# A change to a kernel

A Trainium2 kernel in Tile. Each change is traced through the code before it is run; then its result is given, and at the end why.

## The inputs

From the reference program:

~~~python
D_MODEL = 2048
BATCH = 1
SEQ = 256
DEPTH = 1
GRID_W = 64
CTX_LEN = 256
RWKV_HEADS = 16
RWKV_HEAD_DIM = 64
RWKV_DIM = RWKV_HEADS * RWKV_HEAD_DIM
DECAY_LORA = 96
AAA_LORA = 96
GATE_LORA = 256
RWKV_COLS = 3 * RWKV_DIM + 2 * DECAY_LORA + 2 * AAA_LORA + GATE_LORA
DIFF_HEADS = 8
DIFF_QK_DIM = 64
DIFF_V_DIM = 2 * DIFF_QK_DIM
DIFF_DIM = DIFF_HEADS * DIFF_V_DIM
DIFF_QK_COLS = DIFF_HEADS * 2 * DIFF_QK_DIM
DIFF_COLS = 2 * DIFF_QK_COLS + DIFF_DIM
DIFF_SCALE = DIFF_QK_DIM ** -0.5
ROPE_THETA = 10000.0
Q_BLOCK = 128
GATE_COLS = 2 * D_MODEL
N_IN = RWKV_COLS + DIFF_COLS + GATE_COLS
N_GROUPS = 4
EXPERTS_PER_GROUP = 8
N_EXPERTS = N_GROUPS * EXPERTS_PER_GROUP
TOP_K = 2
D_EXPERT = 512
MOE_BLOCK = 128
NORM_EPS = 1e-6
SUBLN_EPS = 1e-5
LNX_EPS = 64e-5
kernel_name = "hybrid_rwkv7_diffattn_hmoe_dit"
_first_inputs = setup_inputs
_narrow_inputs = setup_inputs
~~~

The reference program's inputs, by name, type and shape:

~~~text
x: float32 [1, 256, 2048]
c: float32 [1, 2048]
ctx: float32 [1, 256, 2048]
c_ctx: float32 [2048]
ada_w: float32 [1, 2048, 12288]
ada_b: float32 [1, 12288]
norm1_g: float32 [1, 2048]
norm2_g: float32 [1, 2048]
w_in: float32 [1, 2048, 10880]
shift_mu: float32 [1, 3712]
rwkv_w0: float32 [1, 2, 1024]
rwkv_w2: float32 [1, 2, 96, 1024]
rwkv_a0: float32 [1, 2, 1024]
rwkv_a2: float32 [1, 2, 96, 1024]
rwkv_g2: float32 [1, 256, 1024]
rwkv_k_k: float32 [1, 1024]
rwkv_k_a: float32 [1, 1024]
rwkv_r_k: float32 [1, 16, 64]
rwkv_lnx_g: float32 [1, 1024]
rwkv_lnx_b: float32 [1, 1024]
qn_g: float32 [1, 64]
kn_g: float32 [1, 64]
diff_lambda: float32 [1, 4, 64]
subln_g: float32 [1, 128]
w_pa: float32 [1, 1024, 2048]
w_pb: float32 [1, 1024, 2048]
w_out: float32 [1, 2048, 2048]
router_g_w: float32 [1, 2048, 4]
router_g_b: float32 [1, 4]
router_e_w: float32 [1, 2048, 32]
router_e_b: float32 [1, 32]
exp_w1: float32 [1, 32, 2048, 512]
exp_w3: float32 [1, 32, 2048, 512]
exp_w2: float32 [1, 32, 512, 2048]
~~~

## The kernel

This version passes the check below. Parts that the changes do not touch are left out, as marked.

~~~python
import math
from contextlib import ExitStack
import numpy as np
import concourse.bass as bass
import concourse.tile as tile
from concourse import mybir
F32 = mybir.dt.float32
F32R = mybir.dt.float32r
I32 = mybir.dt.int32
AF = mybir.ActivationFunctionType
ALU = mybir.AluOpType
AX = mybir.AxisListType
PSUM = bass.MemoryType.PSUM
DRAM = bass.MemoryType.DRAM
P = 128
D = 2048
KT = 16
T = 256
TT = 512
O_DIFF = 3712
O_GATE = 6784
C = 64
H2 = (slice(0, 64), slice(64, 128))
NC = 8
E = 32
# ... lines 26 to 37 left out
PP = {}
# ... lines 39 to 43 left out
NPP = _o
# ... lines 45 to 74 left out
def rope_tables():
# ... lines 76 to 78 left out
    cs, sn = np.cos(ang), np.sin(ang)
    cs = np.stack([cs, cs], 2).reshape(T, 64)
    sn = np.stack([-sn, sn], 2).reshape(T, 64)
    t = [x.reshape(2, P, 64).transpose(1, 0, 2).reshape(P, 128) for x in (cs, sn)]
    return np.ascontiguousarray(np.concatenate(t, 1).astype(np.float32))
def pack_params(a):
# ... lines 85 to 94 left out
    o, _ = PP["mul"]
# ... lines 96 to 125 left out
    at, o = {}, 0
    for x in p:
        at[x] = o
# ... lines 129 to 152 left out
class Body:
    def __init__(self, tc, I, out, dbg=None, stop=None):
        self.tc, self.nc, self.I, self.out = tc, tc.nc, I, out
# ... lines 156 to 170 left out
    def run(self):
        nc, I = self.nc, self.I
        self.K = {}
        cp = self.pool("const")
        self.consts(cp, 0, NC0)
        self.ident = self.K["ident"]
# ... lines 177 to 194 left out
    def mixer(self, es):
        nc, I = self.nc, self.I
# ... lines 197 to 200 left out
        self.cp = self.pool("mconst", es=esm)
        self.pp = self.cp.tile([P, NPP], F32, name="pp")
# ... lines 203 to 211 left out
        with ExitStack() as es1:
# ... lines 213 to 235 left out
            with ExitStack() as es2:
                self.rw = self.pool("rw", es=es2)
                st = self.interleave(self.feats(0), 1.234)
# ... lines 239 to 251 left out
    def plan(self):
        win = "w_in"
        S = []
# ... lines 255 to 272 left out
        A = tm(1024, xc, self.dk, 3)
# ... lines 274 to 296 left out
        self.steps, self.done, self.at, self.credit, self.low = S, set(), None, 0.0, None
# ... lines 298 to 311 left out
        raw, parts, at = [], [], 0
        self.free, used = [None] * RAW0, []
        for src, split, fn, _ in self.steps:
# ... lines 315 to 350 left out
    def step(self):
# ... lines 352 to 361 left out
        self.at = None
# ... lines 363 to 382 left out
    def fm_steps(self, w, kt, col, M, names, finish, begin=None):
# ... lines 384 to 452 left out
    def after(self, m, last):
        self.tc.add_manual_dep(m.ins, last.ins.name, mybir.DependencyInfo(mybir.DependencyClass.NoSync,
                                                                          mybir.DependencyReason.DATA), reason="order")
# ... lines 456 to 484 left out
    def ada_rest(self):
        nc, I = self.nc, self.I
        steps = []
        for s in range(8):
            bank = []
            c0 = 4096 + s * 1024
            def fn(raw, k, h, bank=bank, c0=c0, s=s):
                end = k == KT - 1 and h == 1
                if k == 0 and h == 0:
                    bank.append(self.psd.tile([P, 256], F32, tag="ada", name="ada"))
                    if s < ADAV:
                        bank.append(self.sh.tile([P, 4, 256], F32, tag="ada", name="ada"))
# ... lines 497 to 503 left out
                for j in range(4 * end) if s < ADAV else (2 * h, 2 * h + 1):
                    js = slice(32 * j, 32 * j + 32)
                    if s < ADAV:
                        nc.tensor.matmul(b[js, :], self.K["ones"][:, 0:32], bank[1][:, j, :], start=True, stop=True,
                                         tile_position=(0, 32 * j))
# ... lines 509 to 512 left out
                if end:
# ... lines 514 to 518 left out
                    if s // 2 == 1:
                        pt = self.ps.tile([P, 512], F32, tag="ps", name="pt")
# ... lines 521 to 532 left out
    def ada_first(self, c, w):
        n = 1024 // w
        steps = []
        for s in range(2):
            bank = []
            def fn(raw, k0, s=s, bank=bank):
                if k0 == 0:
                    bank.append(self.ps.tile([P, 512], F32, tag="ps", name="ada")[:, 0:w])
                for k in range(k0, k0 + n):
                    j = slice(k % 4 * 32, k % 4 * 32 + 32)
                    self.nc.tensor.matmul(bank[0][j, :], self.cs[:, k, :], raw[:, k - k0, :], start=(k < 4), stop=(k >= KT - 4),
                                          tile_position=(0, j.start))
# ... lines 545 to 552 left out
    def startup(self):
        nc, I, V, cp, sp = self.nc, self.I, self.V, self.cp, self.sp
# ... lines 555 to 558 left out
        self.cs = cs = cp.tile([P, KT, 32], F32, name="cs")
# ... lines 560 to 573 left out
    def tokens(self):
        nc = self.nc
        for k in range(KT):
            pt = self.psa.tile([P, 512], F32, tag="acc", name="pt")
            for i in range(4):
                nc.tensor.transpose(pt[:, i * P:(i + 1) * P], self.xt[:, i, k * P:(k + 1) * P], self.ident)
            if k % 2:
                nc.vector.tensor_copy(self.xn[:, k, :], pt)
            else:
                nc.scalar.copy(self.xn[:, k, :], pt)
        self.free += [self.xt[:, i, j:j + 1024] for i in range(4) for j in range(0, D, 1024)]
    def modulate(self, k0, n, s, bank):
        nc, V, xn = self.nc, self.V, self.xn
        row = self.sp.tile([P, 512], F32, tag="row", name="row", bufs=2)[:, 0:n * P]
        nc.scalar.copy(row, bank)
        pt = self.ps.tile([P, 512], F32, tag="ps", name="pt")[:, 0:n * P]
        for q in range(n):
            nc.tensor.transpose(pt[:, q * P:(q + 1) * P], row[:, q * P:(q + 1) * P], self.ident)
        ks = slice(k0, k0 + n)
        m = self.ms[:, s, ks, :]
        nc.vector.tensor_reduce(m, pt.rearrange("p (q j r) -> p q r j", q=n, j=4)[:, :, 0:2, :], AX.X, ALU.add)
        bias = V["adab"][:, s * KT + k0:s * KT + k0 + n].unsqueeze(2).to_broadcast([P, n, 2])
# ... lines 596 to 599 left out
        nc.vector.tensor_tensor(m, m, V["g1"][:, ks].unsqueeze(2).to_broadcast([P, n, 2]), ALU.mult)
# ... lines 601 to 616 left out
    def merge_steps(self, f, b):
        nc = self.nc
        g = []
        def begin():
            for j in range(2):
                g.append([])
                for c in range(b, 2):
                    t = self.mp.tile([P, T], F32, tag=f"g{c}", name=f"g{c}", bufs=2)
                    nc.sync.dma_start(t, self.gate[c * KT + f + j])
                    g[j].append(t)
# ... lines 627 to 635 left out
        return self.fm_steps(("w_pa", "w_pb")[b], 8, f * P, P, "rd"[b], finish, begin)
# ... lines 637 to 639 left out
        nc, I = self.nc, self.I
# ... lines 641 to 659 left out
    def wout_steps(self):
        nc = self.nc
        S = []
        rb = [None]
        blocks = [(0, 512), (512, 512), (1024, 512), (1536, 256), (1792, 256)]
        for n, (c0, wd) in enumerate(blocks):
            ns = slice(c0, c0 + wd)
            acc, g = [], []
            kn, end = 1024 // wd * KC // 4, n == len(blocks) - 1
            def fn(k0, hi, lo, n=n, ns=ns, acc=acc, g=g, wd=wd, kn=kn, end=end):
                if k0 == 0:
                    acc.extend(self.psa.tile([P, 512], F32, tag="acc", name="acc")[:, 0:wd] for _ in range(2))
                    g.extend(self.mq.tile([P, 512], F32, tag=t, name=t)[:, 0:wd] for t in ("gt1", "sc2", "g2"))
                    for t, row in zip(g, (self.mod[0:1, ns], self.mod[2:3, ns], self.I["norm2_g"][:, ns])):
                        nc.sync.dma_start(t, row.to_broadcast([P, wd]))
# ... lines 675 to 679 left out
                for i in range(2):
                    for k in range(k0, k0 + kn):
                        mh, ml = self.mixed(k)
                        for q, (a, b) in enumerate(((mh, hi), (mh, lo), (ml, hi))):
# ... lines 684 to 686 left out
                if n and k0 in (4, 8, 12):
                    next(rb[0])
                if k0 + kn == KT:
# ... lines 690 to 699 left out
                    else:
                        rb[0] = self.router_block(*blocks[n], last=n == len(blocks) - 2)
            S += [(self.part(x), True, lambda hi, lo, k0=x[1], fn=fn: fn(k0, hi, lo), 0.65 * KC) for x in wout_parts(c0, wd)]
        return S
    def router_inputs(self):
        nc, I, mp = self.nc, self.I, self.mq
# ... lines 706 to 709 left out
        nc.sync.dma_start(brt, I["br"].unsqueeze(1))
        self.pl = self.psl.tile([P, 512], F32, tag="pl", name="pl")
        pt = self.ps.tile([P, 512], F32, tag="ps", name="pt")
        for k in range(KT):
            nc.tensor.matmul(pt[0:36, 0:1], self.wr[:, k, :], self.sh2c[:, k:k + 1], start=(k == 0), stop=(k == KT - 1))
        lc = mp.tile([36, P], F32, name="lc")
        nc.vector.tensor_scalar(lc, self.K["ones"][0:36], pt[0:36, 0:1], brt, ALU.mult, ALU.add)
        nc.tensor.transpose(pt[:, 128:164], lc, self.ident[0:36, 0:36])
        self.lcs = mp.tile([P, 36], F32, name="lcs")
        nc.vector.tensor_copy(self.lcs, pt[:, 128:164])
    def router_block(self, c0, wd, last):
        nc = self.nc
        hts = []
        for k in range(0, wd, T):
            pt = self.ps.tile([P, 512], F32, tag="ps", name="pt")
            for j in range(2):
                for i in range(2):
                    nc.tensor.transpose(pt[:, (j * 2 + i) * P:(j * 2 + i + 1) * P],
                                        self.xa[:, i, c0 + k + j * P:c0 + k + (j + 1) * P], self.ident)
            hts.append(self.mq.tile([P, 2, T], F32, tag="ht", name="ht", bufs=2))
            nc.scalar.copy(hts[-1], pt.rearrange("p (k t) -> p k t", k=2))
        yield
        for k in range(wd // P):
            kt = c0 // P + k
            nc.tensor.matmul(self.pl[0:36, 0:T], self.wr[:, kt, :], hts[k // 2][:, k % 2, :], start=(kt == 0),
                             stop=(last and k == wd // P - 1))
        yield
        if last:
            lt = self.mq.tile([36, T], F32, name="lt")
            nc.scalar.copy(lt, self.pl[0:36, 0:T])
            self.pt = self.ps.tile([P, 512], F32, tag="ps", name="pt")
            for i in range(2):
                m = nc.tensor.matmul(self.pt[:, i * 36:i * 36 + 36], lt[:, i * P:i * P + P], self.ident[0:36, 0:36], start=(i == 0),
                                     stop=False)
                if i:
                    self.after(m, prev)
                prev = m
        yield
    def router_last(self, c0, wd):
        nc = self.nc
        for i in range(2):
            pt = self.ps.tile([P, 512], F32, tag="ps", name="pt")[:, 0:wd]
            for k in range(0, wd, P):
                nc.tensor.transpose(pt[:, k:k + P], self.xa[:, i, c0 + k:c0 + k + P], self.ident)
            ht = self.mq.tile([P, 512], F32, tag="ht", name="ht", bufs=2)[:, 0:wd]
            nc.scalar.copy(ht, pt)
            for k in range(0, wd, P):
                m = nc.tensor.matmul(self.pt[:, i * 36:i * 36 + 36], ht[:, k:k + P], self.wr[:, (c0 + k) // P, :], start=False,
                                     stop=(i == 1 and k == wd - P))
            if i:
                self.after(m, prev)
            prev = m
    def router_outputs(self):
# ... lines 763 to 768 left out
        for i in range(2):
            nc.vector.scalar_tensor_tensor(self.lg[:, i], self.pt[:, i * 36:i * 36 + 36], self.rs[:, i:i + 1], self.lcs,
                                           ALU.mult, ALU.add)
    def derived(self):
        nc, V, cp = self.nc, self.V, self.cp
        self.S = {}
        def der(name, src, mul, add):
            w = PP[src][1]
            t = cp.tile([P, w], F32, name="d_" + name)
            nc.vector.tensor_scalar(t, V[src], mul, add, ALU.mult, ALU.add)
            self.S[name] = t
        for m in ("mu", "mul", "mug"):
            der(m + "_h", m, 0.5, 0.0)
            der(m + "_1", m, -1.0, 1.0)
        der("w0n", "w0", -1.0, 0.0)
        der("a0n", "a0", -1.0, 0.0)
        der("ka1", "ka", -1.0, 1.0)
# ... lines 786 to 791 stand in the diff
    def sigmoid(self, src, dst, scale=-1.0, nbias=0.0, post=None):
        nc = self.nc
        n = dst.shape[0]
        nc.scalar.activation(dst, src, AF.Exp, scale=scale, bias=nbias)
        nc.vector.tensor_scalar_min(dst, dst, 1e30)
        nc.scalar.activation(dst, dst, AF.Ln, bias=self.B["one"][:n])
        nc.scalar.activation(dst, dst, AF.Exp, scale=-1.0, bias=0.0 if post is None else post[:n])
    def rsqrt(self, src, dst, scale, eps):
        nc = self.nc
# ... lines 801 to 813 left out
    def split(self, src, hi, lo, eng=None):
        self.nc.scalar.copy(hi, src)
        (eng or self.nc.vector).tensor_tensor(lo, src, f32(hi), ALU.subtract)
    def shift(self, acc, M, mu_h, mu_1, n):
        nc = self.nc
        pad = self.sh.tile([P, n, 258], F32, tag="pad", name="pad")
        nc.gpsimd.memset(pad[:M, :n, 0:1], 0.0)
        nc.gpsimd.memset(pad[:M, :n, 257:258], 0.0)
        src = acc[:M, :n * T].rearrange("p (s t) -> p s t", s=n)
        nc.scalar.copy(pad[:M, :n, 1:257], src)
        nb = self.sh.tile([P, n, T], F32, tag="nb", name="nb")
        nc.gpsimd.tensor_tensor(nb[:M, :n, :], pad[:M, :n, 0:256], pad[:M, :n, 2:258], ALU.add)
        out = self.sh.tile([P, n, T], F32, tag="own", name="own")
        nc.scalar.activation(out[:M, :n, :], src, AF.Copy, scale=mu_1)
        nc.vector.scalar_tensor_tensor(out[:M, :n, :], nb[:M, :n, :], mu_h, out[:M, :n, :], ALU.mult, ALU.add)
        return out
    def rwkv_all(self, st):
        nc, tail = self.nc, iter(())
        for q in range(4):
            for w in self.within(st[0]):
                yield w * (0.8408 if q < 3 else 0.0)
            yield from self.braid(self.within(st[1]), tail, q)
            nxt = yield from self.deltas(st, q)
            tail = self.tail(st, q)
            st = nxt
        yield "x"
# ... lines 840 to 845 stand in the diff
    def braid(self, a, b, q):
        live = [a, b]
        while live:
            for g in list(live):
                w = next(g, None)
                if w is None:
                    live.remove(g)
                else:
                    yield w if isinstance(w, str) else w * (0.77 if q < 3 else 1.2705) * (1.0 if len(live) == 1 else 0.5)
    def feat(self, hp):
        nc, I, S, V, K = self.nc, self.I, self.S, self.V, self.K
        pst, tl = self.pst, self.rwt
        col = lambda a, i=hp: a[:, i:i + 1]
        c3 = lambda ap: ap.rearrange("p (c t) -> p c t", c=NC)
        fs = slice(hp * P, hp * P + P)
        o = hp % 2
        yield f"kvr{hp // 2}"
        t = {}
        for base, nm, n in ((8, "k", TT), (16, "v", TT), (0, "r", T)):
            t[nm] = tl(nm if n == T or nm == "k" else f"v{o}", [P, n])
            nc.sync.dma_start(t[nm], self.kvr[base + hp])
        r, k, v = t["r"], t["k"], t["v"]
        sq = tl("sq", [P, TT], tag="t1")
        nc.scalar.activation(sq, k, AF.Square, scale=col(V["kk"]))
        yield 1.5
        pk = pst("pk")
        nc.tensor.matmul(pk, K["bones"], sq, start=True, stop=True)
        yield 0.753
        kkn = tl("kkn", [P, TT])
        self.rsqrt(pk, kkn, 1.0, self.B["e12"])
# ... lines 876 to 882 stand in the diff
            lw = tl("lw", [96, TT], tag="lw")
            nc.sync.dma_start(w2, I["rwkv_w2"][0, d, :, fs])
            nc.sync.dma_start(a2, I["rwkv_a2"][0, d, :, fs])
            nc.sync.dma_start(lw, self.lora[d])
            yield 2.034
            pw = pst("pw")
            nc.tensor.matmul(pw, w2, lw, start=True, stop=True)
            yield 0.436
            la = tl("la", [96, TT], tag="lw")
# ... lines 892 to 896 left out
            self.sigmoid(pw, ld, nbias=col(S["w0n"], d * 8 + hp), post=self.B["mhalf"])
# ... lines 898 to 900 left out
            nc.vector.tensor_tensor_scan(along(cum), K["reset"], along(ld), 0.0, ALU.mult, ALU.add)
            a = tl("a", [P, TT], tag="t4")
            self.sigmoid(pa, a, nbias=col(S["a0n"], d * 8 + hp))
            yield 2.244
            cx = tl("cx", [P, NC, C + 1])
            edge = 0 if d == 0 else C
            nc.gpsimd.memset(cx[:, :, edge:edge + 1], 1.0)
            incl = cx[:, :, 1:C + 1] if d == 0 else cx[:, :, 0:C]
            excl = cx[:, :, 0:C] if d == 0 else cx[:, :, 1:C + 1]
            nc.scalar.activation(incl, c3(cum), AF.Exp, scale=-1.0)
            ic = tl("ic", [P, TT], tag="t3")
            nc.scalar.activation(ic, cum, AF.Exp)
            f = tl("f", [P, TT], tag="t5")
            nc.scalar.activation(f, a, AF.Identity, scale=col(V["ka"]), bias=col(S["ka1"]))
            yield 1.0
            if d == 0:
                nc.gpsimd.tensor_copy(fsum, f[:, T:])
            else:
# ... lines 919 to 938 stand in the diff
        yield 0.5
        pcf = pst("pcf")
        nc.tensor.matmul(pcf[:, 0:T], K["bones"], fsum, start=True, stop=True)
        nc.vector.tensor_tensor(bon, pcf[:, 0:T], v[:, T:], ALU.mult)
        st["bon"] = bon
        return st
    def within(self, st):
        nc, K = self.nc, self.K
        pst, tl = self.pst, self.rwt
        o, kq, pr = st["o"], st["kq"], st["pr"]
        st["A"] = A = self.rb.tile([P, 2, NC, 2, C], F32, tag=f"A{o}", name="A")
        st["M"] = M = self.rb.tile([P, 2, 4, 2, C], F32, tag=f"M{o}", name="M")
        if o == 0:
            self.dg16 = self.rb.tile([P, 2, 16, 32], F32, tag="s", name="diag")
        for d in range(2):
            n = "0" if d == 0 else str(1 + o)
# ... lines 955 to 961 stand in the diff
            pc = pst("pc")
            for c in range(4):
                nc.tensor.matmul(pc[:, c * P:(c + 1) * P], kq[d][:, c].rearrange("p a s -> p (a s)"), bd[:, c, :],
                                 start=True, stop=True)
            nc.vector.tensor_tensor(A[:, d, 0:4].rearrange("p c h t -> p (c h) t"), pc.rearrange("p (a t) -> p a t", t=C),
                                    mA.to_broadcast([P, 8, C]), ALU.mult)
            yield 0.5
            for c in range(4, NC, 2):
                px = pst("px")
                for i in range(2):
                    nc.tensor.matmul(px[:, i * T:(i + 1) * T].rearrange("p (a x) -> p a x", a=2),
                                     kq[d][:, c + i].rearrange("p a s -> p (a s)"), bd[:, c + i:c + i + 5:4, :],
                                     start=True, stop=True)
                p4 = px.rearrange("p (i a h t) -> p i a h t", i=2, a=2, t=C)
                m4 = [m.unsqueeze(1).to_broadcast([P, 2, 2, C]) for m in (mA, mM)]
                nc.vector.tensor_tensor(A[:, d, c:c + 2], p4[:, :, 0], m4[0], ALU.mult)
                nc.vector.tensor_tensor(M[:, d, c - 4:c - 2], p4[:, :, 1], m4[1], ALU.mult)
                yield 0.5
            for i in range(2):
                rs = self.rows(o, i)
                nc.scalar.copy(self.dg16[rs, d], A[rs, d, :, :, 32 * i:32 * i + 32].rearrange("p c h t -> p (c h) t"))
        st["kt"] = kt = self.rb.tile([P, 2 * NC, P], F32, tag=f"kt{o}", name="kt")
        for d in range(2):
            for h4 in range(2):
                pq = pst("pq")
                for c in range(4):
                    nc.tensor.transpose(pq[:, c * P:(c + 1) * P], kq[d][:, h4 * 4 + c].rearrange("p a s -> p (a s)"),
                                        self.ident)
                c0 = d * NC + h4 * 4
                nc.scalar.copy(kt[:, c0:c0 + 4, :], pq.rearrange("p (c f) -> p c f", c=4))
                yield 0.3
    def values(self, st):
        nc, pst = self.nc, self.pst
        o, v, A = st["o"], st["v"], st["A"]
        vs, us = H2[o], H2[1 - o]
        st["vu"] = vu = self.rb.tile([P, 2 * NC, P], F32, tag=f"vu{o}", name="vu")
        for h4 in range(2):
            pv = pst("pv")
            for c in range(4):
                nc.tensor.matmul(pv[vs, c * P:(c + 1) * P], v[:, (h4 * 4 + c) * C:(h4 * 4 + c + 1) * C], self.ident,
                                 start=True, stop=True, tile_position=(0, o * 64))
            for d in range(2):
                c0 = d * NC + h4 * 4
                nc.scalar.copy(vu[vs, c0:c0 + 4, :], pv[vs, :].rearrange("p (c f) -> p c f", c=4))
            yield
        for d in range(2):
            for h4 in range(2):
                pb = pst("pb")
                c0 = d * NC + h4 * 4
                for c in range(4):
                    for h in range(2):
                        nc.tensor.matmul(pb[us, c * P + h * 64:c * P + h * 64 + 64], A[vs, d, h4 * 4 + c, h, :],
                                         vu[vs, c0 + c, H2[h]], start=True, stop=True,
                                         tile_position=(o * 64, (1 - o) * 64))
# ... lines 1016 to 1024 stand in the diff
        self.low = nc.gpsimd
        for n, w in enumerate(self.inverse([s["A"] for s in st])):
            if n % 2:
                next(side, None)
            yield w * (1.0 if q < 3 else 0.731)
        for _ in side:
            pass
        self.low = None
        fe, nxt = (self.feats(q + 1) if q < 3 else iter(())), [None]
        def ahead(n):
            for _ in range(n):
                try:
                    w = next(fe)
                except StopIteration as e:
                    if e.value is not None:
                        nxt[0] = e.value
# ... lines 1041 to 1117 stand in the diff
        nc.scalar.copy(self.y, py.rearrange("p (o t) -> p o t", o=2))
        yield 0.0
        return nxt[0]
    def tail(self, st, q):
        nc, I, V, K = self.nc, self.I, self.V, self.K
        pst, tl = self.pst, self.rwt
        y = self.y
        two = lambda ap: ap.rearrange("p (o t) -> p o t", o=2)
        g2 = tl("g2", [P, 2, T], tag="t2")
# ... lines 1127 to 1130 left out
        nc.tensor.matmul(two(pm), self.bmean, y, start=True, stop=True)
        yield 0.5 if q < 3 else 0.0285
        nc.vector.tensor_tensor(y, y, two(pm), ALU.subtract)
# ... lines 1134 to 1137 left out
        nc.tensor.matmul(two(pm2), self.bmean, ysq, start=True, stop=True)
        yield 0.5
        rs = tl("rs", [P, 2, T], tag="t4")
        self.rsqrt(two(pm2), rs, 1.0, self.B["lnx"])
        yield 0.5 if q < 3 else 0.595
        nc.vector.tensor_tensor(y, y, rs, ALU.mult)
        pg = pst("pg")
        for o in range(2):
            hp = 2 * q + o
            nc.scalar.activation(y[:, o], y[:, o], AF.Identity, scale=V["lg"][:, hp:hp + 1], bias=V["lb"][:, hp:hp + 1])
            for a in range(2):
                nc.tensor.matmul(pg[:, o * T:(o + 1) * T], g2[:, a, o * P:(o + 1) * P], sxg[:, a, :],
                                 start=(a == 0), stop=(a == 1))
        yield 0.5 if q < 3 else 0.0
        for o in range(2):
            nc.vector.tensor_tensor(y[:, o], y[:, o], st[o]["bon"], ALU.add)
        yield 0.5 if q < 3 else 0.2765
        nc.vector.tensor_tensor(y, y, two(pg), ALU.mult)
# ... lines 1156 to 1163 left out
    def rows(self, o, i):
        return slice((1 - o) * 64 + 32 * i, (1 - o) * 64 + 32 * i + 32)
    def inverse(self, As):
        nc, tl, pst = self.nc, self.rwt, self.pst
        NB = 2 * NC * 2
        Av = [A.rearrange("p d c h t -> p (d c h) t") for A in As]
# ... lines 1170 to 1177 left out
        for s in range(30, -1, -1):
            n = 31 - s
            nc.vector.tensor_tensor(prod[:, :n, :n], z[:, s + 1:, s + 1:], na[:, s, s + 1:].unsqueeze(1).to_broadcast([P, n, n]),
# ... lines 1181 to 1185 left out
        Z = self.rb.tile([P, NB, 32], F32, tag="s", name="Z")
        nc.vector.transpose(Z.rearrange("p n t -> p t n"), z)
        yield 3.077
        for g in range(2):
            ph = [pst("ph") for _ in range(2)]
            for o in range(2):
                r0, r1 = rows(o, 0), rows(o, 1)
                for n in range(16):
                    m = g * 16 + n
                    nc.tensor.matmul(ph[o][r1, n * 32:n * 32 + 32], Av[o][r0, m, 32:64], ZT[r0, m, :],
                                     start=True, stop=True, tile_position=(r0.start, r1.start))
                nc.scalar.copy(H[r1, g * 16:g * 16 + 16], ph[o][r1, :].rearrange("p (n t) -> p n t", n=16))
            yield 0.7
            pz = [pst("pz") for _ in range(2)]
            for o in range(2):
                r0, r1 = rows(o, 0), rows(o, 1)
                for n in range(16):
                    m = g * 16 + n
                    nc.tensor.matmul(pz[o][r0, n * 32:n * 32 + 32], H[r1, m, :], Z[r1, m, :],
                                     start=True, stop=True, tile_position=(r1.start, r0.start))
                nc.scalar.copy(Av[o][r0, g * 16:g * 16 + 16, 32:64], pz[o][r0, :].rearrange("p (n t) -> p n t", n=16))
                nc.scalar.copy(Av[o][rows(o, g), :, 32 * g:32 * g + 32], Z[rows(o, g)])
            yield 0.7
    def pst(self, name):
        return self.ps.tile([P, 512], F32, tag="ps", name=name)
    def rwt(self, name, shape, bufs=1, tag=None):
        return self.rw.tile(shape, F32, tag=tag or name, name=name, bufs=bufs)
    def diff(self):
        nc, I, K = self.nc, self.I, self.K
        df = self.df
        pst = self.pst
        def tl(name, shape, bufs=1, tag=None):
            return df.tile(shape, F32, tag=tag or name, name=name, bufs=bufs)
        dl = tl("dl", [P, 4, 64], tag="sq")
        nc.sync.dma_start(dl, I["diff_lambda"][0].unsqueeze(0).to_broadcast([P, 4, 64]))
# ... lines 1221 to 1231 left out
        st = tl("st", [P, 4, 2, 64])
        gk = tl("gk", [P, 64])
        hab = lambda ap: ap.rearrange("p (h a b) -> p h a b", h=2, a=2)
        for i, n in enumerate(("qn_g", "kn_g")):
            gb = gk if i else tl("gq", [P, 64], tag="p1")
            nc.sync.dma_start(gb, I[n][0].unsqueeze(0).to_broadcast([P, 64]))
            for t in range(2):
                ts = slice(t * 64, t * 64 + 64)
                for m in range(2):
                    nc.gpsimd.tensor_tensor(ct[:, 2 * i + t, m, :], rope[:, 0, ts], gb, ALU.mult)
                    nc.gpsimd.tensor_tensor(hab(st[:, 2 * i + t, m, :]), hab(rope[:, 1, ts]), hab(gb)[:, :, ::-1, :], ALU.mult)
# ... lines 1243 to 1246 left out
        def prepare(h):
            g, hs = h // 2, slice((h % 2) * P, (h % 2) * P + P)
# ... lines 1249 to 1264 left out
            nc.vector.tensor_tensor(seg, seg, rs.unsqueeze(2).to_broadcast([P, 12, 64]), ALU.mult)
# ... lines 1266 to 1270 left out
            nc.gpsimd.tensor_tensor(swp(t1), swp(flat(qk[:, 0:4, :]))[:, :, ::-1, :],
                                    swp(st.rearrange("p a m d -> p (a m d)")), ALU.mult)
            nc.vector.tensor_tensor(flat(ro[:, 0:4, :]), flat(qk[:, 0:4, :]), ct.rearrange("p a m d -> p (a m d)"), ALU.mult)
            yield 0.7
            nc.gpsimd.tensor_tensor(ro[:, 4:6, :].rearrange("p a (m d) -> p (a m) d", m=2),
                                    qk[:, 4:6, :].rearrange("p a (m d) -> p (a m) d", m=2),
                                    gk.unsqueeze(1).to_broadcast([P, 4, 64]), ALU.mult)
# ... lines 1278 to 1280 left out
            for a in range(2):
                nc.tensor.transpose(pq[:, a * P:(a + 1) * P], ro[:, a, :], self.ident)
            qT = qz[h % 2]
            for m in range(2):
                nc.scalar.copy(qT[H2[m], m, :], pq[H2[m], 0:T])
            yield 0.5
            pk = pst("pk")
            for a in range(4):
                nc.tensor.transpose(pk[:, a * P:(a + 1) * P], ro[:, 2 + a, :], self.ident)
            kT = tl("kT", [P, 512], 2)
            nc.scalar.copy(kT, pk)
            return qT, kT, vt
        def attend(h, qT, kT, vt):
            oT = tl("o", [P, T])
            for t in range(2):
                ts = slice(t * P, t * P + P)
                pm, r = [], []
                for m in range(2):
# ... lines 1299 to 1309 left out
                    pm.append(p)
                    r.append(sm)
# ... lines 1312 to 1316 left out
                for k in range(4):
                    nc.tensor.transpose(pa[:, k * P:(k + 1) * P], pm[0][:, k * P:(k + 1) * P], self.ident)
                aT = tl("aT", [P, 4, P])
                nc.scalar.copy(aT, pa.rearrange("p (k q) -> p k q", k=4))
# ... lines 1321 to 1329 left out
            pn = pst("pn")
# ... lines 1331 to 1354 left out
    def route(self, lg, tl):
        nc, K = self.nc, self.K
        V = nc.vector
# ... lines 1358 to 1380 left out
            V.tensor_tensor(c[:, a, :, 8:16], c[:, a, :, 8:16], K["before"].rearrange("p (j k) -> p j k", j=8), ALU.mult)
# ... lines 1382 to 1385 left out
        S = tl("S", [P, 2, E])
# ... lines 1387 to 1391 left out
        def gates():
# ... lines 1393 to 1406 left out
            pg = tl("pg", [P, 2])
# ... lines 1408 to 1417 left out
            G = tl("G", [P, 2, E])
# ... lines 1419 to 1421 left out
    def moe(self, es):
        nc, I, K, sh2c = self.nc, self.I, self.K, self.sh2c
        mo = self.pool("mo", es=es)
        ps = self.pool("mps", 2, PSUM, es=es)
        def tl(name, shape, bufs=1, tag=None, dt=F32):
            return mo.tile(shape, dt, tag=tag or name, name=name, bufs=bufs)
        def pst(tag, bufs=2):
            return ps.tile([P, 512], F32, tag=tag, name="p" + tag, bufs=bufs)
# ... lines 1430 to 1438 left out
        R = tl("R", [P, 2, E])
        for i in range(2):
            pr = pst("t")
# ... lines 1442 to 1454 left out
        G = gates()
        self.tap("G", G)
        chunks, prev = [0], [None]
# ... lines 1458 to 1478 left out
        def gates_of(pg):
            pt = pst("t")
# ... lines 1481 to 1488 left out
        def turned(hm):
            pt = pst("t")
# ... lines 1491 to 1505 left out
        def gate_places(e0):
            pg = tl("pg", [P, 2, P], 2)
# ... lines 1508 to 1512 left out
        order = ExitStack()
        order.enter_context(self.tc.manual_schedule(engines={mybir.EngineType.PE}))
# ... lines 1515 to 1517 left out
        for pi in range(E // 2):
# ... lines 1519 to 1522 left out
            pg = gate_places(e0)
# ... lines 1524 to 1545 left out
            pt = gates_of(pg)
# ... lines 1547 to 1558 left out
            def down(w, hs, n):
                wd = hs.stop - hs.start
                o = pst("o", 4)[:, 0:wd]
                for f in range(4):
                    for e in range(2):
                        es_ = slice(e * 64, e * 64 + 64)
                        nc.tensor.matmul(o[es_, :], hT[:, f, es_], w[e][:, f, hs], start=(f == 0), stop=(f == 3),
                                         tile_position=(0, e * 64))
# ... lines 1567 to 1609 left out
        with self.tc.If(most > SLOTS):
            nc.vector.memset(acc, 0.0)
            with self.tc.For_i(0, E, 1) as e:
# ... lines 1613 to 1616 left out
                for b in range(2):
                    pe = tl("pe", [P, 2, P], 2)
                    pg = tl("pg", [P, 2, P], 2)
# ... lines 1620 to 1670 left out
~~~

## The check

Each version is built for the chip and then run in the instruction-level simulator with its race detector on. The run must end, and the outputs must be finite and agree with the reference within bounds. A version can fail by a data race, a semaphore race, a deadlock, NaN or inf, wrong values, a read of memory that it has not written, or a refusal by the build. The simulator fills memory that was never written with NaN and refuses most reads of bytes that still belong to an earlier tile. Tile gives a tile its slot at its first write; tiles of one tag take their slots in the order in which the code first writes them, while other ready work may be reordered; a deadlock over slots is found when the kernel is built.

## Change 1, to the kernel above

~~~diff
--- before.py
+++ after.py
@@ -786,6 +786,8 @@
         der("sg8", "sg", 0.8, 0.0)
         self.zb = cp.tile([1, TT], mybir.dt.bfloat16, name="zb")
         nc.vector.memset(self.zb, 0.0)
+        self.eye2 = cp.tile([P, C], F32, name="eye2")
+        nc.vector.tensor_tensor(self.eye2, self.ident[:, 0:C], self.ident[:, C:], ALU.add)
         t = cp.tile([P, P], F32, name="bmean")
         nc.vector.tensor_scalar_mul(t, self.K["bones"], 1.0 / 64)
         self.bmean = t
@@ -840,6 +842,7 @@
         yield from tail
     def feats(self, q):
         self.ce = self.rwt("ce", [P, 2, 2, NC], 2)
+        self.pt = [self.rwt(f"P{d}", [P, NC, 2, C]) for d in range(2)]
         a = yield from self.feat(2 * q)
         b = yield from self.feat(2 * q + 1)
         return a, b
@@ -876,7 +879,7 @@
         nc.vector.scalar_tensor_tensor(kkn, k, col(V["kk"]), kkn, ALU.mult, ALU.mult)
         yield 1.0
         fsum = bon = tl("bon", [P, T], 2, tag=f"bon{o}")
-        st = dict(hp=hp, o=o, v=v, kq=[], pr=[], ce=self.ce)
+        st = dict(hp=hp, o=o, v=v, kq=[], pr=[self.pt[d][:, :, 1 - o, :] for d in range(2)], r=[], ce=self.ce)
         for d in range(2):
             w2 = tl("w2", [96, P])
             a2 = tl("a2", [96, P])
@@ -919,20 +922,20 @@
                 nc.gpsimd.tensor_tensor(fsum, fsum, f[:, T:], ALU.add)
             nc.gpsimd.tensor_tensor(f, f, k, ALU.mult)
             kqd = tl(f"kq{d}", [P, NC, 2, C], tag=f"b{2 * o + d}")
-            prd = tl(f"pr{d}", [P, NC + 4, C], 2, tag=f"pr{2 * o + d}")
+            rd = tl(f"R{d}", [P, 4, C], 2, tag=f"R{2 * o + d}")
             step = 1 - 2 * d
             nc.vector.tensor_tensor(a, a, kkn, ALU.mult)
             yield 0.0
-            nc.vector.tensor_tensor(prd[:, 0:NC, ::step], c3(kkn), excl, ALU.mult)
+            nc.vector.tensor_tensor(st["pr"][d][:, :, ::step], c3(kkn), excl, ALU.mult)
             yield 0.5
             nc.vector.scalar_tensor_tensor(kqd[:, :, 1 - o, ::step], c3(a), -1.0, c3(ic), ALU.mult, ALU.mult)
             yield 0.023
             nc.vector.tensor_tensor(kqd[:, :, o, :], c3(f), c3(ic), ALU.mult)
-            nc.vector.tensor_tensor(prd[:, NC:, :], r.rearrange("p (c t) -> p c t", c=4), incl[:, 4:, :], ALU.mult)
+            nc.vector.tensor_tensor(rd, r.rearrange("p (c t) -> p c t", c=4), incl[:, 4:, :], ALU.mult)
             end = cx[:, :, C if d == 0 else 0].rearrange("p (a b) -> p a b", a=2)
             nc.gpsimd.tensor_copy(self.ce[:, o, d].rearrange("p (a b) -> p a b", a=2), end if d == 0 else end[:, :, ::-1])
             st["kq"].append(kqd)
-            st["pr"].append(prd)
+            st["r"].append(rd)
             yield 0.5
         nc.gpsimd.tensor_tensor(fsum, fsum, k[:, T:], ALU.mult)
         nc.vector.scalar_tensor_tensor(fsum, r, col(V["rk"]), fsum, ALU.mult, ALU.mult)
@@ -955,7 +958,8 @@
             bd = self.rb.tile([P, 2 * NC, P], F32, tag=f"vu{d}", name="bd")
             for h in range(2):
                 nc.gpsimd.memset(bd[H2[h], 0:NC + 4, H2[1 - h]], 0.0)
-                nc.scalar.copy(bd[H2[h], 0:NC + 4, H2[h]], pr[d][H2[h]])
+                nc.scalar.copy(bd[H2[h], 0:NC, H2[h]], pr[d][H2[h]])
+                nc.scalar.copy(bd[H2[h], NC:NC + 4, H2[h]], st["r"][d][H2[h]])
             mA = K["mA" + n].unsqueeze(1)
             mM = K["mM" + n].unsqueeze(1)
             yield 1.5
@@ -1016,9 +1020,17 @@
                 nc.scalar.copy(vu[us, c0:c0 + 4, :], pb[us, :].rearrange("p (c f) -> p c f", c=4))
                 yield
     def deltas(self, st, q):
-        nc, K = self.nc, self.K
+        nc, K, pt = self.nc, self.K, self.pt
         pst, tl, ident = self.pst, self.rwt, self.ident
+        FW, FG, FC, FO = (0.1, 0.1, 0.1, 0.1) if q < 3 else (0.7, 0.7, 0.7, 0.7)
+        W = self.rb.tile([P, 2 * NC, P], F32, tag="W", name="W")
         def side():
+            for dc in range(0, 2 * NC, 4):
+                pp = pst("pp")
+                for c in range(4):
+                    nc.tensor.transpose(pp[:, c * P:(c + 1) * P], pt[dc // NC][:, dc % NC + c].rearrange("p o t -> p (o t)"), ident)
+                nc.scalar.copy(W[:, dc:dc + 4, :], pp.rearrange("p (c f) -> p c f", c=4))
+                yield
             for s in st:
                 yield from self.values(s)
         side = side()
@@ -1041,77 +1053,114 @@
                     return
                 if isinstance(w, str):
                     yield w
+        for dc in range(0, 2 * NC, 4):
+            d, c0 = dc // NC, dc % NC
+            pw = pst("pW")
+            for c in range(4):
+                for h in range(2):
+                    for s in st:
+                        us = H2[1 - s["o"]]
+                        nc.tensor.matmul(pw[us, c * P + h * 64:c * P + h * 64 + 64], s["A"][us, d, c0 + c, h, :],
+                                         W[us, dc + c, H2[h]], start=True, stop=True)
+            (nc.vector.tensor_copy if dc % NC else nc.scalar.copy)(W[:, dc:dc + 4, :], pw.rearrange("p (c f) -> p c f", c=4))
+            for s in st:
+                us = H2[1 - s["o"]]
+                pu = pst("pu")
+                for c in range(4):
+                    for h in range(2):
+                        nc.tensor.matmul(pu[us, c * P + h * 64:c * P + h * 64 + 64], s["A"][us, d, c0 + c, h, :],
+                                         s["vu"][us, dc + c, H2[h]], start=True, stop=True)
+                (nc.scalar.copy if s["o"] else nc.vector.tensor_copy)(
+                    s["vu"][us, dc:dc + 4, :], pu[us].rearrange("p (c f) -> p c f", c=4))
+            yield from ahead(2)
+            yield FW
+        order = [(i, 3 - i if i < 4 else 11 - i) for i in range(NC)]
+        G = self.rb.tile([P, 6, 2, 2, C], F32, tag="A1", name="G")
+        for i in range(0, 6, 2):
+            pg = pst("pG")
+            for j in range(2):
+                for d, c in enumerate(order[i + j + 1]):
+                    for h in range(2):
+                        for s in st:
+                            o, us = s["o"], H2[1 - s["o"]]
+                            n = ((j * 2 + o) * 2 + d) * C
+                            nc.tensor.matmul(pg[H2[h], n:n + C], W[us, d * NC + c, H2[h]], s["kt"][us, d * NC + c, H2[h]],
+                                             start=True, stop=True, tile_position=(us.start, h * 64))
+            nc.vector.tensor_tensor(G[:, i:i + 2].rearrange("p i o d c -> p (i o d) c"), pg.rearrange("p (a c) -> p a c", a=8),
+                                    self.eye2.unsqueeze(1).to_broadcast([P, 8, C]), ALU.add)
+            yield from ahead(2)
+            yield FG
+        state = self.rb.tile([P, 4, 2, 2, C], F32, tag="s", name="state")
+        ce = st[0]["ce"]
+        def added(i):
+            p = pst("pS")
+            for h in range(2):
+                prev = None
+                for s in st:
+                    for d, c in enumerate(order[i]):
+                        n = (2 * s["o"] + d) * C
+                        m = nc.tensor.matmul(p[H2[h], n:n + C], s["kt"][:, d * NC + c, H2[h]], s["vu"][:, d * NC + c, H2[h]],
+                                             start=(prev is None), stop=(i == 0 and n == 3 * C), tile_position=(0, h * 64))
+                        if prev is not None:
+                            self.after(m, prev)
+                        prev = m
+            return p
         py = self.psx.tile([P, 512], F32, tag="py", name="py")
         nc.tensor.matmul(py, self.zb[:, 0:P], self.zb, start=True, stop=False)
-        state = self.rb.tile([P, 2, 2, 2, C], F32, tag="s", name="state")
-        ce = st[0]["ce"]
-        for i in range(NC):
-            cs = (i, 3 - i if i < 4 else 11 - i)
-            so, sn = (state[:, (i + e) % 2] for e in range(2))
-            two = slice(cs[0], NC + cs[1] + 1, NC + cs[1] - cs[0])
-            if i:
-                pb = [pst("pb") for _ in range(2)]
-                for s in st:
-                    o, us = s["o"], H2[1 - s["o"]]
-                    for d, c in enumerate(cs):
-                        m = nc.tensor.matmul(pb[1 - o][us, d * C:(d + 1) * C], ident[us, us], s["vu"][us, d * NC + c, H2[1 - o]],
-                                             start=(d == 0), stop=False)
-                        if d:
-                            self.after(m, prev)
-                        prev = m
-                    for h in (1 - o, o):
-                        for d, c in enumerate(cs):
-                            m = nc.tensor.matmul(pb[h][us, d * C:(d + 1) * C], s["pr"][d][H2[h], c, :], so[H2[h], o, d, :],
-                                                 start=(h == o), stop=(h == o or d == 1), tile_position=(h * 64, (1 - o) * 64))
-                            if h != o:
-                                self.after(m, prev)
-                                prev = m
-                for s in st:
-                    o, us = s["o"], H2[1 - s["o"]]
-                    p = [t[us, 0:2 * C].rearrange("p (d f) -> p d f", d=2) for t in pb]
-                    u = [s["vu"][us, two, H2[h]] for h in range(2)]
-                    nc.scalar.copy(u[1 - o], p[1 - o])
-                    nc.vector.tensor_tensor(u[o], u[o], p[o], ALU.add)
-                yield from ahead(2)
-                yield 0.0162 if q < 3 else 0.0168
-            pu = []
+        def free(i):
             for s in st:
                 o, us = s["o"], H2[1 - s["o"]]
-                p = pst("pu")
-                for d, c in enumerate(cs):
+                for d, c in enumerate(order[i]):
                     for h in range(2):
-                        nc.tensor.matmul(p[us, d * P + h * 64:d * P + h * 64 + 64], s["A"][us, d, c, h, :],
-                                         s["vu"][us, d * NC + c, H2[h]], start=True, stop=True)
-                pu.append(p)
-            for s, p in zip(st, pu):
-                us = H2[1 - s["o"]]
-                (nc.scalar.copy if s["o"] else nc.vector.tensor_copy)(
-                    s["vu"][us, two, :], p[us, 0:T].rearrange("p (d f) -> p d f", d=2))
-            yield from ahead(2)
-            yield 0.0056 if q < 3 else 0.3457
-            if i < NC - 1:
-                p = pst("pS")
-                for s in st:
-                    for d, c in enumerate(cs):
-                        for h in range(2):
-                            n = (2 * s["o"] + d) * C
-                            nc.tensor.matmul(p[H2[h], n:n + C], s["kt"][:, d * NC + c, H2[h]], s["vu"][:, d * NC + c, H2[h]],
-                                             start=True, stop=True, tile_position=(0, h * 64))
-                p = p[:, 0:4 * C].rearrange("p (o d v) -> p o d v", o=2, d=2)
-                if i:
-                    nc.vector.tensor_tensor(sn, p, so, ALU.add)
-                nc.vector.tensor_tensor(sn, sn if i else p, ce[:, :, :, i:i + 1].to_broadcast([P, 2, 2, C]), ALU.mult)
-            if i >= 4:
-                for s in st:
-                    for d, c in enumerate(cs):
-                        t0 = s["o"] * T + (c - 4) * C
-                        for h in range(2):
-                            nc.tensor.matmul(py[H2[h], t0:t0 + C], so[H2[h], s["o"], d, :], s["pr"][d][H2[h], c + 4, :],
-                                             start=False, stop=False, tile_position=(h * 64, h * 64))
-                            nc.tensor.matmul(py[H2[h], t0:t0 + C], s["vu"][:, d * NC + c, H2[h]], s["M"][:, d, c - 4, h, :],
-                                             start=False, stop=False, tile_position=(0, h * 64))
-            yield from ahead(2)
-            yield 0.0216 if q < 3 else 0.6
+                        nc.tensor.matmul(py[H2[h], o * T + (c - 4) * C:o * T + (c - 3) * C], s["vu"][:, d * NC + c, H2[h]],
+                                         s["M"][:, d, c - 4, h, :], start=False, stop=False, tile_position=(0, h * 64))
+        def reff(d):
+            pr = pst("pR")
+            for c in range(4):
+                for h in range(2):
+                    for s in st:
+                        o, us = s["o"], H2[1 - s["o"]]
+                        n = (c * 2 + o) * C
+                        nc.tensor.matmul(pr[H2[h], n:n + C], W[us, d * NC + 4 + c, H2[h]], s["M"][us, d, c, h, :],
+                                         start=True, stop=True, tile_position=(us.start, h * 64))
+            for s in st:
+                r = s["r"][d]
+                nc.vector.tensor_tensor(r, r, pr.rearrange("p (c o t) -> p o c t", c=4, o=2)[:, s["o"]], ALU.add)
+        p = added(0)
+        for i in range(NC - 1):
+            pn = added(i + 1) if i < NC - 2 else None
+            sn = state[:, (i + 1) % 4]
+            if i:
+                so = state[:, i % 4]
+                for h in range(2):
+                    prev = None
+                    for s in st:
+                        o = s["o"]
+                        for d in range(2):
+                            n = (2 * o + d) * C
+                            m = nc.tensor.matmul(p[H2[h], n:n + C], G[H2[h], i - 1, o, d, :], so[H2[h], o, d, :],
+                                                 start=False, stop=(n == 3 * C), tile_position=(h * 64, h * 64))
+                            if prev is not None:
+                                self.after(m, prev)
+                            prev = m
+            nc.vector.tensor_tensor(sn, p[:, 0:4 * C].rearrange("p (o d v) -> p o d v", o=2, d=2),
+                                    ce[:, :, :, i:i + 1].to_broadcast([P, 2, 2, C]), ALU.mult)
+            p = pn
+            if i < 2:
+                reff(i)
+            elif i < 6:
+                free(i + 2)
+            yield from ahead(4)
+            yield FC
+        for i in range(4, NC):
+            for s in st:
+                o = s["o"]
+                for d, c in enumerate(order[i]):
+                    for h in range(2):
+                        nc.tensor.matmul(py[H2[h], o * T + (c - 4) * C:o * T + (c - 3) * C], state[H2[h], i % 4, o, d, :],
+                                         s["r"][d][H2[h], c - 4, :], start=False, stop=False, tile_position=(h * 64, h * 64))
+            yield from ahead(4)
+            yield FO
         nc.tensor.matmul(py, self.zb[:, 0:P], self.zb, start=False, stop=True)
         yield from ahead(100)
         self.y = tl("y", [P, 2, T], tag="t1")
~~~

### Trace

1. Hunks in order.
- `derived`: new `eye2` [128, 64], the sum of the two halves of `ident`.
- `feats`: new `self.pt`, tags `P0`, `P1`, [128, 8, 2, 64], bufs 1, shared by both head pairs of one `feats` call.
- `feat`: `st["pr"][d]` becomes the view `pt[d][:, :, 1-o, :]`; `prd` (tags `pr0..3`, bufs 2) is replaced by `rd` (tags `R0..3`, [128, 4, 64], bufs 2).
- `within`: `bd` is filled by two copies, from `pr` and from `r`.
- `deltas`: new `W` [128, 16, 128]; transposes `pp`; matmul groups `pW`, `pu`, `pG`, `pS`, `pR` in tag `ps`; `G` in tag `A1`; `state` grows to 4 slots in tag `s`; the `py` matmuls are regrouped.

2. `eye2`. `ident[:, 0:64]` is 1 at (p, p) for p < 64, and `ident[:, 64:]` is 1 at (p, p-64) for p ≥ 64. The sum is a 64×64 identity on each half. Both inputs are in SBUF from partition 0. It is written in `derived`, before any read.

3. `pt` and `rd`. `feat(2q)` writes `pt[d][:, :, 1, ::step]` and `feat(2q+1)` writes index 0, for d = 0 and 1, so all bytes are written before `within`. `deltas` captures `pt = self.pt` on entry, before `ahead` starts `feats(q+1)`. With bufs 1, the first write of the next `P0` waits for the release of the old one. Its readers are the `bd` copies and the `pp` transposes. The `bd` copies are issued in `within`, before `deltas`, and `for _ in side: pass` drains the `pp` transposes before the first `ahead`, so no cycle forms. `rd` has 2 slots, so `feats(q+1)` writes the other slot while the last loop reads `s["r"][d]`.

4. `bd`. Rows 0:8 take `pr[d][H2[h]]`, shape [64, 8, 64]. Rows 8:12 take `r[d][H2[h]]`, shape [64, 4, 64]. Together they cover the 0:12 of the old single copy.

5. `W` fill. For dc = 0, 4, 8, 12, `pt[dc//8][:, dc%8 + c]` is [128, 128] contiguous as (o t). The transpose puts index 1-o on partitions `H2[1-o]`, which is `us` for pair o. Four fp32 transposes fill columns 0:512 of one `pp` tile, and all 16 rows of `W` are written.

6. `pW`. Loop order is c, h, s. For o = 0, `us` = 64:128: operands start at partition 64 and the output lies on 64:128. For o = 1, operands start at 0 and the output lies on 0:64. Consecutive matmuls come from different row tiles into one bank, but on quadrants 2-3 against 0-1. The Trainium skill, page "PSUM — Partial Sum Buffer", gives the measured collision for two row tiles as one bank × quadrant. These quadrants are disjoint, so the measured condition is not met, although the vendor wording it quotes speaks of the whole bank. The copy into `W[:, dc:dc+4]` follows the matmuls that read those rows through the tile dependency.

7. `pu`. Each s has its own tile and one row tile `us`; only `pu[us]` is read, all 512 columns written. One row tile per bank closes it.

8. `pG`. One tile `pg` per i = 0, 2, 4. The line is `nc.tensor.matmul(pg[H2[h], n:n + C], W[us, ...], s["kt"][us, ...], tile_position=(us.start, h * 64))`, with `for s in st` innermost. First trip, i = 0, j = 0, d = 0, c = `order[1][0]` = 1, h = 0:
- s with o = 0: `us.start` = 64, n = 0, output `pg[0:64, 0:64]`, tile (64, 0).
- s with o = 1: `us.start` = 0, n = ((0·2+1)·2+0)·64 = 128, output `pg[0:64, 128:192]`, tile (0, 0).

Then h = 1 repeats this on partitions 64:128 with tiles (64, 64) and (0, 64). The last trip, j = 1, d = 1, gives n = 320 and 448 in the same bank.

9. Do these two writes collide? They are K = 64, M = 64 tiles of one mode, rows 64 and 0, both on quadrants 0-1 of the single bank of `pg`, 64 fp32 columns each. The same PSUM page states that different row tiles cannot use one bank at the same time, that software must synchronise them, and that such writes into one bank × quadrant raise the collision error from 4 columns up. The Trainium skill, page "TensorE: Matmul & The Clock Gate", states that matmuls in distinct row groups run concurrently, a few ns apart, though they start and end in program order. That order does not keep the writes apart. Tile gives two TensorE instructions queue order only. The column ranges are disjoint, no line between them waits on a semaphore, and no `after` is present; `after` is a NoSync edge in any case. The removed code gave each row tile its own tile, `pb[h]` at row `h * 64`. This is a PSUM bank conflict in the first `pG` trip of q = 0.

10. `reff`. `pr[H2[h], n:n+C]` with n = (c·2+o)·64 and `tile_position=(us.start, h*64)`: for c = 0, h = 0, row 64 writes `[0:64, 0:64]` and row 0 writes `[0:64, 64:128]`. The same conflict recurs at i = 0 and 1.

11. Tag `A1`. `G` is 6·2·2·64·4 = 6144 bytes, under the 8192 of `A`. Its first write waits for the last reader of `st[1]["A"]`, the `pu` matmuls at dc = 12, issued earlier. Slot order is sound.

12. `added` and the state loop. Per h, the first matmul has `start=True`, clearing bits on its two quadrants; the other three (n = 64, 128, 192) overwrite on clear bits, held in order by `after`. The later `G` matmuls accumulate with `start=False` at tile (h·64, h·64), one row tile per half. These follow full-row matmuls into the same quadrants, with `added(i+1)` between. States: i = 0 writes slot 1, i = 3 slot 0, i = 6 slot 3. The last loop reads slots 0..3, which hold states 4..7. `G[i-1]` runs 0..5 and belongs to `order[i]`. `free` covers orders 4..7, with c-4 in 0..3. Indices agree.

13. `ps` slots and space. `p`, `pn` and `pR` or a `feat` tile are live together, three slots; the pool's bufs are in lines left out. In `rw`, `pr0..3` (4·2·3072 = 24576 bytes) give way to `P0,P1` (8192) and `R0..3` (8192). `rb` gains `W` (8192), the constants gain 256. Net +64 bytes; the total cannot be formed.

14. Weighing. Slots, coverage and indices close. The row-tile conflict in `pG` is written into adjacent instructions with nothing separating them, and it recurs in `reff`. A build refusal or slot deadlock would come earlier, but no printed line shows one. The forecast is a PSUM bank conflict, met first at `pG` in q = 0.

Verdict before the run: it fails with a data race (chance of passing: 14 in 100).

### Result

The version failed with a data race.

~~~text
PsumBankConflict: PSUM bank conflict (core 0): PE WRITE(pG_9819) and the earlier PE WRITE(pG_9819) both use PSUM bank 4, partitions 0-31, and nothing orders them: the earlier instruction is PE instruction #5568 and engine PE is only synchronized with PE instructions through #5545. PSUM collision: two Tensor Engine matmuls from different row tiles (stationary operands at SBUF partitions 64 and 0, tiling mode 64x64) write the same PSUM bank quadrant (partitions 0-63 and 0-63) without ordering. The PE array runs different row tiles of one tiling mode concurrently; on trn2 this is NRT error 1004 (PSUM_COLLISION) at 4 or more fp32 columns per matmul and silently wrong sums at 1-2 columns.
Prior Instruction I-9820 :  PE Matmult wait:S[DVE_49]>=952 out=[dt.float32@pG_9819_set:[[512, 64], [1, 64]]] in=[dt.float32@kt_8897_set+131200:[[2048, 64], [1, 64]], dt.float32@W_9039_set+131200:[[2048, 64], [1, 64]]] start_tensor_calc=True stop_tensor_calc=True tile_size=(64, 64) tile_position=(64, 0) 
Current Instruction I-9821 :  PE Matmult out=[dt.float32@pG_9819_set+128:[[512, 64], [1, 64]]] in=[dt.float32@kt_9002_set+128:[[2048, 64], [1, 64]], dt.float32@W_9039_set+128:[[2048, 64], [1, 64]]] start_tensor_calc=True stop_tensor_calc=True tile_size=(64, 64) tile_position=(0, 0) 
~~~

## Trying a fix

Steps 8 and 9 found this fault: I-9820 is the o = 0 write at tile position (64, 0), I-9821 the o = 1 write at (0, 0), offset 128, in bank 4. Step 10's `reff` repeats it. Each pair member needs its own PSUM tile, as step 7's `pu` has.

~~~diff
--- before.py
+++ after.py
@@ -1078,15 +1078,15 @@
         G = self.rb.tile([P, 6, 2, 2, C], F32, tag="A1", name="G")
         for i in range(0, 6, 2):
-            pg = pst("pG")
-            for j in range(2):
-                for d, c in enumerate(order[i + j + 1]):
-                    for h in range(2):
-                        for s in st:
-                            o, us = s["o"], H2[1 - s["o"]]
-                            n = ((j * 2 + o) * 2 + d) * C
+            for s in st:
+                o, us = s["o"], H2[1 - s["o"]]
+                pg = pst("pG")
+                for j in range(2):
+                    for d, c in enumerate(order[i + j + 1]):
+                        for h in range(2):
+                            n = (j * 2 + d) * C
                             nc.tensor.matmul(pg[H2[h], n:n + C], W[us, d * NC + c, H2[h]], s["kt"][us, d * NC + c, H2[h]],
                                              start=True, stop=True, tile_position=(us.start, h * 64))
-            nc.vector.tensor_tensor(G[:, i:i + 2].rearrange("p i o d c -> p (i o d) c"), pg.rearrange("p (a c) -> p a c", a=8),
-                                    self.eye2.unsqueeze(1).to_broadcast([P, 8, C]), ALU.add)
+                nc.vector.tensor_tensor(G[:, i:i + 2, o], pg[:, 0:4 * C].rearrange("p (j d c) -> p j d c", j=2, d=2),
+                                        self.eye2.unsqueeze(1).unsqueeze(1).to_broadcast([P, 2, 2, C]), ALU.add)
             yield from ahead(2)
             yield FG
@@ -1116,15 +1116,13 @@
                                          s["M"][:, d, c - 4, h, :], start=False, stop=False, tile_position=(0, h * 64))
         def reff(d):
-            pr = pst("pR")
-            for c in range(4):
-                for h in range(2):
-                    for s in st:
-                        o, us = s["o"], H2[1 - s["o"]]
-                        n = (c * 2 + o) * C
-                        nc.tensor.matmul(pr[H2[h], n:n + C], W[us, d * NC + 4 + c, H2[h]], s["M"][us, d, c, h, :],
+            for s in st:
+                us = H2[1 - s["o"]]
+                pr = pst("pR")
+                for c in range(4):
+                    for h in range(2):
+                        nc.tensor.matmul(pr[H2[h], c * C:(c + 1) * C], W[us, d * NC + 4 + c, H2[h]], s["M"][us, d, c, h, :],
                                          start=True, stop=True, tile_position=(us.start, h * 64))
-            for s in st:
                 r = s["r"][d]
-                nc.vector.tensor_tensor(r, r, pr.rearrange("p (c o t) -> p o c t", c=4, o=2)[:, s["o"]], ALU.add)
+                nc.vector.tensor_tensor(r, r, pr[:, 0:4 * C].rearrange("p (c t) -> p c t", c=4), ALU.add)
         p = added(0)
         for i in range(NC - 1):
~~~

Each `pG` and `pR` tile now receives one row tile only, and a reused bank waits for the vector read that empties it. All 256 used columns are written before that read, and `G` keeps its layout. SBUF use is unchanged. `p`, `pn` and one `pR` must still fit the tag `ps`, as before. What remains is a wrong value or an accumulation fault in the new state loop, which the first fault kept from running. Chance of passing: 80 in 100.

The patched version passed the check.

The pass confirms that one PSUM tile per member of the pair removes the conflict in `pG`, and that the state loop agrees with the reference; the patched version was not run on a chip. This cures the fault. The `reff` half was not tested alone. The patch gives up the alternation of the two row tiles in adjacent matmuls and the single vector add per `pG` group. `eye2`, `W`, `G` and `reff` stay.

## Why change 1 failed

The rule stands in the message and agrees with the Trainium skill, page "PSUM — Partial Sum Buffer": row tiles of one tiling mode that write one bank × quadrant unsynchronised collide, with error 1004 from 4 columns up. Disjoint columns do not help, so a chip would be harmed too. The kernel before the change was protected by `pb[h]`, one tile per row tile.

The trace in hindsight. Steps 8 and 9 decided it. Step 10's second fault, in `reff`, was never reported by a run, since the first stopped earlier; the patched version mends it too. Step 6 is supported: no patch touches `pW`, and the patched version ran through it with no report; that settles nothing for the chip. Step 13 is false in one figure: 8192 bytes freed in `rw`, 8192 added for `W` and 256 for `eye2` give a net of +256 bytes, not +64; the forecast did not rest on it. Step 13 left the `ps` bufs and the space total open, as they rest on left-out lines; the patched version passed, so neither refused the build nor deadlocked. Step 12 is also inexact at i = 6: `pn` is None there, so no `added(i + 1)` stands between; the forecast did not rest on this either. The patch leaves step 12's mix of full-row and 64-row matmuls in one bank as it was.

To carry over. When a change packs `tile_position` matmuls into one PSUM tile, list row start, output partitions and bank for each of them, and compare all of them, not only neighbours: writes from different row tiles of one mode to the same bank and quadrant must be kept apart, even with disjoint columns. Separate PSUM tiles do this under Tile, and so does a real wait for the earlier write to complete; queue order or a NoSync edge does not.
